# A change to a kernel

A Trainium2 kernel in Tile. Each change is traced through the code before it is run; then its result is given, and at the end why.

## The inputs

From the reference program:

~~~python
D_MODEL = 1024
BATCH = 1
SEQ = 1024
DEPTH = 1
CHUNK = 64
D_POOL = D_MODEL // 2
POOL_WINDOWS = (2, 4, 8, 16)
POOL_GROUPS = len(POOL_WINDOWS)
POOL_GC = D_POOL // POOL_GROUPS
D_MLSTM = D_MODEL // 2
N_HEADS = 4
HEAD_DIM = D_MLSTM // N_HEADS
CONV_K = 4
N_GROUPS = 4
EXPERTS_PER_GROUP = 8
N_EXPERTS = N_GROUPS * EXPERTS_PER_GROUP
TOP_K = 2
D_EXPERT = D_MODEL // 2
MOE_BLOCK = 128
EPS = 1e-6
SPLIT_SIZES = (D_POOL, D_MLSTM, D_MLSTM, D_MLSTM, D_MLSTM, N_HEADS, N_HEADS, D_MODEL, D_MODEL)
N_IN = sum(SPLIT_SIZES)
kernel_name = "hybrid_pool_mlstm_hmoe_block"
_drawn_inputs = setup_inputs
def setup_inputs(seed: int = 0) -> dict:
    key = jax.random.key(seed)
    ks = jax.random.split(key, 24)
    nrm = jax.random.normal
    f32 = jnp.float32
    x = nrm(ks[0], (BATCH, SEQ, D_MODEL), f32)
    g_mix = 1.0 + 0.1 * nrm(ks[1], (DEPTH, D_MODEL), f32)
    w_in = nrm(ks[2], (DEPTH, D_MODEL, N_IN), f32) * D_MODEL ** -0.5
    b_i = 0.1 * nrm(ks[3], (DEPTH, N_HEADS), f32)
    b_f = jnp.linspace(3.0, 6.0, N_HEADS, dtype=f32)[None] + 0.1 * nrm(ks[4], (DEPTH, N_HEADS), f32)
    b_if = jnp.concatenate([b_i, b_f], axis=-1)
    conv_q = nrm(ks[5], (DEPTH, CONV_K, D_MLSTM), f32) * CONV_K ** -0.5
    conv_k = nrm(ks[6], (DEPTH, CONV_K, D_MLSTM), f32) * CONV_K ** -0.5
    g_head = 1.0 + 0.1 * nrm(ks[7], (DEPTH, D_MLSTM), f32)
    w_pool = nrm(ks[8], (DEPTH, POOL_GROUPS, POOL_GC, POOL_GC), f32) * POOL_GC ** -0.5
    pool_scale = 1.0 + 0.1 * nrm(ks[9], (DEPTH, D_POOL), f32)
    w_br_a = nrm(ks[10], (DEPTH, D_POOL, D_MODEL), f32) * D_POOL ** -0.5
    w_br_b = nrm(ks[11], (DEPTH, D_MLSTM, D_MODEL), f32) * D_MLSTM ** -0.5
    w_out = nrm(ks[12], (DEPTH, D_MODEL, D_MODEL), f32) * D_MODEL ** -0.5
    g_ffn = 1.0 + 0.1 * nrm(ks[13], (DEPTH, D_MODEL), f32)
    w_rg = nrm(ks[14], (DEPTH, D_MODEL, N_GROUPS), f32) * D_MODEL ** -0.5
    b_rg = 0.01 * nrm(ks[15], (DEPTH, N_GROUPS), f32)
    w_re = nrm(ks[16], (DEPTH, D_MODEL, N_EXPERTS), f32) * D_MODEL ** -0.5
    b_re = 0.01 * nrm(ks[17], (DEPTH, N_EXPERTS), f32)
    w_e_gate = nrm(ks[18], (DEPTH, N_EXPERTS, D_MODEL, D_EXPERT), f32) * D_MODEL ** -0.5
    w_e_up = nrm(ks[19], (DEPTH, N_EXPERTS, D_MODEL, D_EXPERT), f32) * D_MODEL ** -0.5
    w_e_down = nrm(ks[20], (DEPTH, N_EXPERTS, D_EXPERT, D_MODEL), f32) * D_EXPERT ** -0.5
    g_final = 1.0 + 0.1 * nrm(ks[21], (D_MODEL,), f32)
    return {"x": x, "g_mix": g_mix, "w_in": w_in, "b_if": b_if, "conv_q": conv_q,
            "conv_k": conv_k, "g_head": g_head, "w_pool": w_pool, "pool_scale": pool_scale,
            "w_br_a": w_br_a, "w_br_b": w_br_b, "w_out": w_out, "g_ffn": g_ffn,
            "w_rg": w_rg, "b_rg": b_rg, "w_re": w_re, "b_re": b_re, "w_e_gate": w_e_gate,
            "w_e_up": w_e_up, "w_e_down": w_e_down, "g_final": g_final}
def setup_inputs(seed=0):
    import zlib
    import numpy as np
    out = dict(_drawn_inputs(seed))
    spreads = {}
    factors = {'b_rg': 42.114, 'b_re': 6.237}
    for name, (base, spread) in spreads.items():
        noise = np.random.default_rng([zlib.crc32(name.encode()), seed]).standard_normal(out[name].shape)
        drawn = base * np.exp(spread * noise) if base else spread * noise
        out[name] = __import__('jax').numpy.asarray(drawn.astype(out[name].dtype))
    for name, factor in factors.items():
        out[name] = (out[name] * factor).astype(out[name].dtype)
    return out
~~~

## The kernel

This version passes the check below. Parts that the changes do not touch are left out, as marked.

~~~python
from contextlib import ExitStack
import concourse.bass as bass
import concourse.tile as tile
from concourse import mybir
from concourse.bass import ds
from concourse.masks import make_identity
from concourse._compat import with_exitstack
F32 = mybir.dt.float32
F32R = mybir.dt.float32r
BF = mybir.dt.bfloat16
I32 = mybir.dt.int32
U32 = mybir.dt.uint32
AF = mybir.ActivationFunctionType
OP = mybir.AluOpType
AX = mybir.AxisListType
P = 128
S = 1024
D = 1024
KT = D // P
TT = S // P
HS = 512
TH = HS // P
DP = 512
H = 4
DH = 128
NE = 32
NG = 4
EG = 8
FE = 512
# ... lines 30 to 34 left out
def kernel_body(
    ctx: ExitStack, tc: tile.TileContext,
    x, g_mix, w_in, b_if, conv_q, conv_k, g_head, w_pool, pool_scale, w_br_a, w_br_b, w_out,
    g_ffn, w_rg, b_rg, w_re, b_re, w_gate, w_up, w_down, g_final, out, dbg=None,
):
    nc = tc.nc
    dbg = dbg or (lambda name, ap: None)
    PSUM = bass.MemoryType.PSUM
    xf = x.rearrange("b s d -> (b s) d")
    of = out.rearrange("b s d -> (b s) d")
    w_in = w_in[0]
    w_br_a, w_br_b, w_out = w_br_a[0], w_br_b[0], w_out[0]
    w_gate, w_up, w_down = w_gate[0], w_up[0], w_down[0]
    cp = ctx.enter_context(tc.tile_pool(name="cp", bufs=1))
    dram = ctx.enter_context(tc.tile_pool(name="dram", bufs=1, space=bass.MemoryType.DRAM))
    xtd = dram.tile([S, D], F32, name="xtd")
    x1d = dram.tile([S, D], F32, name="x1d")
    yd = dram.tile([2 * S, D], F32, name="yd")
    def bcast(row, n):
        return bass.AP(tensor=row.tensor, offset=row.offset, ap=[[0, P], [1, n]])
    identf = cp.tile([P, P], F32, name="identf")
    iotaf = cp.tile([P, P], F32, name="iotaf")
    pcol = cp.tile([P, 1], F32, name="pcol")
    gates = cp.tile([P, TT, 2], F32, name="gates")
# ... lines 59 to 61 left out
    dst = cp.tile([P, NE], I32, name="dst")
    nov_i = cp.tile([1, 1], I32, name="nov_i")
    etab = cp.tile([P, 16], F32, name="etab")
    btab = cp.tile([P, 16], F32, name="btab")
    etab_i = cp.tile([1, 16], I32, name="etab_i")
    dn = ctx.enter_context(ExitStack())
    cd = dn.enter_context(tc.tile_pool(name="cd", bufs=1))
# ... lines 69 to 79 stand in the diff
        return pp.tile(shape, F32, name=name, tag="acc", bufs=4)
    def mps(shape, name):
        return pp.tile(shape, F32, name=name, tag="mps", bufs=4)
    xr = [t4([P, D], F32, f"xr{t}") for t in range(2)]
    gmixb = cd.tile([P, D], F32, name="gmixb", tag="gb", bufs=2)
    nc.sync.dma_start(xr[0], xf[0:P])
# ... lines 86 to 95 stand in the diff
    iota_i = t2([P, P], I32, "iota_i")
# ... lines 97 to 106 stand in the diff
        nc.vector.tensor_copy(identb, identf)
        nc.vector.tensor_scalar(maskn, jp, 0.0, NEG, op0=OP.is_lt, op1=OP.mult)
        nc.vector.tensor_scalar(ustrict, jp, 0.0, None, op0=OP.is_gt)
        nc.vector.tensor_copy(iotaf, iota_i)
        nc.vector.tensor_copy(pcol, pcol_i)
        for n, sr in ((0, conv_q), (1, conv_k)):
            nc.sync.dma_start(chv[16 * n:16 * n + 16], sr[0].rearrange("j (c p) -> (j c) p", p=P))
        nc.sync.dma_start(chv[32:36], pool_scale[0].rearrange("(c p) -> c p", p=P))
        nc.sync.dma_start(chv[36:44], g_ffn[0].rearrange("(c p) -> c p", p=P))
        nc.sync.dma_start(gheadb, bcast(g_head[0], DP))
        tpc = mps([P, 44], "tpc")
        nc.tensor.transpose(tpc, chv, identf[0:44, 0:44])
        nc.vector.tensor_scalar(chn[:, 0:32], tpc[:, 0:32], 0.5, None, op0=OP.mult)
        nc.vector.tensor_copy(chn[:, 32:44], tpc[:, 32:44])
        nc.sync.dma_start(wpl_r, w_pool[0].rearrange("g c d -> c g d"))
        split(wpl_h, wpl_l, wpl_r)
# ... lines 123 to 140 stand in the diff
    nc.gpsimd.memset(enc, 0.0)
    tp1 = cd.tile([P, TT], F32, name="tp1")
    for t in range(TT):
        nc.gpsimd.memset(tp1[:, t:t + 1], float(t + 1))
# ... lines 145 to 151 stand in the diff
        ti = sm.tile(shape, I32, name=pool_name + "i", tag="ni" + str(shape[1]))
        if fast:
            nc.scalar.activation(y, v, AF.Sqrt)
            nc.vector.reciprocal(y, y)
        else:
            nc.vector.tensor_single_scalar(ti, v.bitcast(I32), 1, op=OP.logical_shift_right)
            nc.vector.tensor_scalar(y.bitcast(I32), ti, -1, 0x5F3759DF, op0=OP.mult, op1=OP.add)
        n = 1 if fast else 3
        for it in range(n):
            nc.vector.tensor_tensor(a, y, y, op=OP.mult)
            nc.vector.scalar_tensor_tensor(a, a, -0.5, v, op0=OP.mult, op1=OP.mult)
            nc.vector.scalar_tensor_tensor(out_ap if it == n - 1 else y, a, 1.5, y, op0=OP.add, op1=OP.mult)
    def split(hi, lo, src):
        nc.scalar.activation(hi, src, AF.Copy)
        nc.vector.tensor_tensor(lo, src, hi.bitcast(F32), op=OP.subtract)
# ... lines 167 to 181 stand in the diff
        nc.tensor.matmul(o, al, bh, start=False, stop=last)
    st = {}
    man = ctx.enter_context(ExitStack())
    man.enter_context(tc.manual_schedule(engines={mybir.EngineType.PE}))
    def p0(hf, t):
# ... lines 187 to 201 left out
        ss = sm.tile([P, 1], F32, name=f"ss{g}", tag="ss")
        nc.scalar.activation(xn, xt, AF.Square, accum_out=ss)
        rs = sm.tile([P, 1], F32, name=f"rs{g}", tag="rs")
# ... lines 205 to 207 left out
        for i in range(2):
            tp = mps([P, 4, P], f"htp{g}{i}")
            for k in range(4):
                kk = 4 * i + k
                nc.tensor.transpose(tp[:, k, :], xn[:, kk * P:(kk + 1) * P], identf)
            split(st["hh", hf][i][:, :, t * P:(t + 1) * P], st["hl", hf][i][:, :, t * P:(t + 1) * P], tp)
    def zT(hf, o, piece):
        wh, wl = piece
        hh, hl = st["hh", hf], st["hl", hf]
# ... lines 217 to 226 stand in the diff
            split(ifh[:, :, 32 * a:32 * a + 4], ifl[:, :, 32 * a:32 * a + 4], raw[:, :, 4 * a:4 * a + 4])
        ifp = acc([P, HS], f"ifp{hf}")
        zT(hf, ifp, (ifh, ifl))
        i_s = t2([H, HS], F32, f"i_s{hf}")
        f_s = t2([H, HS], F32, f"f_s{hf}")
        nc.scalar.activation(i_s, ifp[0:H], AF.Identity, bias=bi[:, 0:1])
        nc.scalar.activation(f_s, ifp[32:32 + H], AF.Identity, bias=bi[:, 1:2])
# ... lines 234 to 237 left out
        nc.vector.scalar_tensor_tensor(f_s, f_s, 0.0, e_s, op0=OP.min, op1=OP.subtract)
        b_s = t2([H, HS], F32, f"b_s{hf}")
        for c in range(TH):
            cs = slice(c * P, (c + 1) * P)
# ... lines 242 to 251 stand in the diff
        for c in range(TH):
            cs = slice(c * P, (c + 1) * P)
            mp_ = mprev if c == 0 else m_s[:, c * P - 1:c * P]
            nc.vector.tensor_scalar(rows[32:32 + H, cs], r_s[:, cs], mp_, None, op0=OP.add)
            nc.vector.tensor_scalar(rows[96:96 + H, cs], rows[0:H, cs], r_s[:, (c + 1) * P - 1:(c + 1) * P],
                                    None, op0=OP.add)
        nc.vector.tensor_copy(mprev, m_s[:, HS - 1:HS])
        st["rows"], st["r"] = rows, r_s
    def u_cols(hf):
        rows = st["rows"]
# ... lines 262 to 281 stand in the diff
        if n == 0 and h == 0:
            st["qk"] = [blk([P, H, HS], F32, f"q{hf}"), blk([P, H, HS], F32, f"k{hf}")]
        o = acc([P, HS], f"z{hf}{n}{h}")
        zT(hf, o, wcol(w_in, C_Q + (n * H + h) * P, KT, f"wq{hf}{n}{h}"))
        zt = t2([P, HS + 3], F32, f"zt{hf}{n}{h}")
        zi = n * H + h
        nc.gpsimd.tensor_copy(zt[:, 0:3], zhist[:, zi, :])
# ... lines 289 to 300 left out
    def u_vo(hf, n, ch):
# ... lines 302 to 308 left out
        hh, hl = st["hh", hf], st["hl", hf]
        c0 = C_V if n == 0 else C_O
        o = [acc([P, 2, 256], f"vo{hf}{n}{ch}{i}") for i in range(2)]
        for kh in range(2):
            wh, wl = wpiece(
# ... lines 314 to 333 left out
        cs = slice(c * P, (c + 1) * P)
# ... lines 335 to 357 left out
            nc.vector.tensor_tensor(kw, ktp, st["wst"][:, c, :][:, :, None].to_broadcast([P, H, P]), op=OP.mult)
            st["kw", c] = kw
    def ml_b(hf, c):
        g = hf * TH + c
        cs = slice(c * P, (c + 1) * P)
        qT, kT = st["qk"]
        v1, wint, dec, pm = st["v1"], st["wint"], st["dec"], st["pm", c]
        C_prev = st.get("C")
        nm = m2([P, H, 130], f"nm{g}")
        for h2 in range(2):
# ... lines 368 to 379 left out
            if g:
                nc.vector.tensor_tensor(nm[:, hs2, 0:129], nm[:, hs2, 0:129], itp[:, :, 0:129], op=OP.add)
            else:
# ... lines 383 to 389 stand in the diff
                    h = 2 * h2 + i
                    nc.tensor.matmul(cps[:, i, 0:129], kw[:, h, :], v1[:, c, h, 0:129], start=True, stop=True)
                for i in range(2):
                    h = 2 * h2 + i
                    if g:
                        nc.vector.scalar_tensor_tensor(C_new[:, h, 0:129], C_prev[:, h, 0:129], dec[:, c, h:h + 1],
                                                       cps[:, i, 0:129], op0=OP.mult, op1=OP.add)
# ... lines 397 to 418 stand in the diff
        for h in range(H):
            nc.vector.tensor_scalar(hm[:, h, :], nm[:, h, 0:P], mv[:, h, 0:1], sc[:, h:h + 1],
                                    op0=OP.subtract, op1=OP.mult)
        nc.vector.tensor_tensor(hm, hm, st["go"][:, c, :].rearrange("p (h e) -> p h e", e=P), op=OP.mult)
        st["hm", c] = hm
    def ml_c(hf, c):
        g = hf * TH + c
        cs = slice(c * P, (c + 1) * P)
# ... lines 427 to 465 left out
        wh, wl = piece
# ... lines 467 to 470 left out
    def u_ga(hf, c):
# ... lines 472 to 479 left out
        yo = acc([P, HS], f"ya{hf}{c}")
        branch(yo, st["bp"], c % 2, st["plh"], st["pll"])
        nc.vector.scalar_tensor_tensor(st["ma", c // 4][:, c % 4, :], th, 1.0, yo, op0=OP.add, op1=OP.mult)
    def u_gb(hf, c):
# ... lines 484 to 492 left out
        yo = acc([P, HS], f"yb{hf}{c}")
        branch(yo, st["bp"], c % 2, st["hmh"], st["hml"])
        mt = t2([P, HS], F32, f"mt{hf}{c}")
        nc.vector.scalar_tensor_tensor(mt, th, 1.0, yo, op0=OP.add, op1=OP.mult)
        nc.vector.tensor_tensor(mt, mt, st["ma", c // 4][:, c % 4, :], op=OP.add)
        split(st["mgh", c // 4][:, c % 4, :], st["mgl", c // 4][:, c % 4, :], mt)
    def p4_start(hf):
        st["gffn"] = cd.tile([P, D], F32, name=f"gffnb{hf}", tag="gb", bufs=2)
# ... lines 501 to 508 left out
        st["x1"] = [x1p[t // 2][:, t % 2, :] for t in range(TH)]
        for t in range(TH):
            g = hf * TH + t
            nc.sync.dma_start(st["x1"][t], xf[g * P:(g + 1) * P])
        st["ssq"] = sm.tile([P, TH, 2], F32, name=f"ssq{hf}", tag="ssq", bufs=1)
    def finish(hf, t, ch, o):
        g = hf * TH + t
# ... lines 516 to 522 stand in the diff
    def rt_tr(hf, t, k2):
        g = hf * TH + t
        if k2 == 0:
            st["xT", t] = t4([P, KT, P], F32, f"xqT{g}")
        tp = mps([P, 4, P], f"xtp{g}{k2}")
        for k in range(4):
            nc.tensor.transpose(tp[:, k, :], st["x1"][t][:, (4 * k2 + k) * P:(4 * k2 + k + 1) * P], identf)
# ... lines 530 to 537 left out
    def wo_stream(ch, kk):
        if kk == 0:
            st["oo"] = [acc([P, 512], f"wo0{ch}{t}") for t in range(TH)]
        wh, wl = wpiece(wo_src(ch, kk), [2, 512], f"wo{ch}{kk}")
# ... lines 542 to 550 left out
    def wo_load(ch):
        woh = [blk([P, 4, 512], F32R, f"woh{ch}{i}") for i in range(2)]
        wol = [blk([P, 4, 512], F32R, f"wol{ch}{i}") for i in range(2)]
        for kk in range(4):
            rw = wp.tile([P, 2, 512], F32, name=f"wor{ch}{kk}", tag="raw", bufs=3)
# ... lines 556 to 575 left out
        rs = sm.tile([P, TH], F32, name=f"frs{hf}", tag="frs", bufs=1)
# ... lines 577 to 613 left out
    def rt_rank(hf):
        hg = slice(hf * TH, hf * TH + TH)
        rs, lg, g8, e8, ef, eh, both = st["rt"]
# ... lines 617 to 631 left out
        if hf == 0:
            for t in range(TH):
                nc.vector.tensor_tensor(prevsum, prevsum, both[:, t, :], op=OP.add)
    def rt_xq(hf):
        rs = st["rt"][0]
# ... lines 637 to 643 stand in the diff
        rs, lg, g8, e8, ef, eh, both = st["rt"]
        ng = sm.tile([P, TH, 4], F32, name=f"ng{hf}", tag="ng", bufs=1)
        ge = sm.tile([P, TH, NG], F32, name=f"ge{hf}", tag="ge", bufs=1)
        nc.vector.tensor_tensor(ge, lg[:, :, 4:8], b3(g8[:, :, 0:1], [P, TH, NG]), op=OP.subtract)
        nc.scalar.activation(ge, ge, AF.Exp)
        nc.vector.reduce_sum(ng[:, :, 0:1], ge, axis=AX.X)
        nc.vector.tensor_tensor(ng[:, :, 1:2], e8[:, :, 1:2], e8[:, :, 0:1], op=OP.subtract)
        nc.scalar.activation(ng[:, :, 1:2], ng[:, :, 1:2], AF.Exp)
        nc.vector.scalar_tensor_tensor(ng[:, :, 0:1], ng[:, :, 1:2], 1.0, ng[:, :, 0:1], op0=OP.add, op1=OP.mult)
        nc.vector.reciprocal(ng[:, :, 0:1], ng[:, :, 0:1])
        nc.vector.tensor_tensor(ng[:, :, 1:2], ng[:, :, 1:2], ng[:, :, 0:1], op=OP.mult)
        nc.vector.tensor_tensor(ng[:, :, 2:3], ng[:, :, 0:1], ng[:, :, 1:2], op=OP.add)
        nc.vector.tensor_tensor(ng[:, :, 3:4], ef[:, :, 0:1], ef[:, :, 1:2], op=OP.is_lt)
        nc.vector.tensor_tensor(ng[:, :, 0:1], ng[:, :, 0:1], ng[:, :, 1:2], op=OP.subtract)
# ... lines 658 to 663 stand in the diff
    for t in range(TH):
        p0(0, t)
    late_consts()
    for hf in range(2):
# ... lines 668 to 709 left out
        if hf == 0:
            for ch in range(2):
                for kk in range(4):
                    wo_stream(ch, kk)
                    if kk % 2:
# ... lines 715 to 723 stand in the diff
                if t:
                    rt_tr(1, t - 1, 1)
# ... lines 726 to 728 left out
            rt_top(1)
            rt_rank(1)
# ... lines 731 to 747 stand in the diff
    idp = mps([P, 3, NE], "idp")
    for n in range(2 * TT):
        nc.tensor.matmul(idp.rearrange("p a e -> p (a e)"), ohr[:, n // 2, n % 2, :],
                         enc[:, n // 2, n % 2, :, :].rearrange("p a e -> p (a e)"),
                         start=n == 0, stop=n == 2 * TT - 1)
    decode(idp, NE, src, dst, sm, "id")
    cnp = mps([P, NE], "cnp")
# ... lines 755 to 800 stand in the diff
            tp = mq.tile([P, 4, P], F32, name=f"tp{e}{k2}", tag="tr", bufs=2)
# ... lines 802 to 931 stand in the diff
def kernel(**inputs):
    import numpy as _np
# ... lines 934 to 939 left out
    for name in _INS:
        a = _np.ascontiguousarray(inputs[name])
        arrays[f"in_{name}_dram"] = a
        args.append(nc.dram_tensor(f"in_{name}_dram", a.shape, _mybir.dt.from_np(a.dtype), kind="ExternalInput").ap())
    for i, (shape, dtype) in enumerate(_OUTS):
        dt = _mybir.dt.from_np(_np.dtype(dtype))
        args.append(nc.dram_tensor(f"out_{i}_dram", shape, dt, kind="ExternalOutput").ap())
# ... lines 947 to 950 left out
~~~

## The check

Each version is built for the chip and then run in the instruction-level simulator with its race detector on. The run must end, and the outputs must be finite and agree with the reference within bounds. A version can fail by a data race, a semaphore race, a deadlock, NaN or inf, wrong values, a read of memory that it has not written, or a refusal by the build. The simulator fills memory that was never written with NaN and refuses most reads of bytes that still belong to an earlier tile. Tile gives a tile its slot at its first write; tiles of one tag take their slots in the order in which the code first writes them, while other ready work may be reordered; a deadlock over slots is found when the kernel is built.

## Change 1, to the kernel above

~~~diff
--- before.py
+++ after.py
@@ -69,11 +69,13 @@
     b8 = dn.enter_context(tc.tile_pool(name="b8", bufs=12))
     wp = dn.enter_context(tc.tile_pool(name="wp", bufs=2))
     sm = dn.enter_context(tc.tile_pool(name="sm", bufs=2))
+    phs = ctx.enter_context(ExitStack())
+    ph = phs.enter_context(tc.tile_pool(name="ph", bufs=1, side="right"))
     pp = dn.enter_context(tc.tile_pool(name="pp", bufs=1, space=PSUM))
     def blk(shape, dt, name):
         return b8.tile(shape, dt, name=name, tag="b8")
     def t2(shape, dt, name):
-        return sm.tile(shape, dt, name=name, tag="t2", bufs=6)
+        return ph.tile(shape, dt, name=name, tag="t2", bufs=6)
     def t4(shape, dt, name):
         return sm.tile(shape, dt, name=name, tag="t4", bufs=4)
     def acc(shape, name):
@@ -86,10 +88,10 @@
     nc.sync.dma_start(gmixb, bcast(g_mix[0], D))
     nc.sync.dma_start(xr[1], xf[P:2 * P])
     make_identity(nc, identf)
-    identb = cd.tile([P, P], BF, name="identb")
+    identb = ph.tile([P, P], BF, name="identb")
     jp = t2([P, P], I32, "jp")
     nc.gpsimd.iota(jp, pattern=[[1, P]], base=0, channel_multiplier=-1)
-    maskn = cd.tile([P, P], BF, name="maskn")
+    maskn = ph.tile([P, P], BF, name="maskn")
     ustrict = cd.tile([P, P], BF, name="ustrict")
     onesb = cd.tile([P, P], BF, name="onesb")
     nc.gpsimd.memset(onesb, 1.0)
@@ -97,10 +99,10 @@
     nc.gpsimd.iota(iota_i, pattern=[[1, P]], base=0, channel_multiplier=0)
     pcol_i = cd.tile([P, 1], I32, name="pcol_i")
     nc.gpsimd.iota(pcol_i, pattern=[[0, 1]], base=0, channel_multiplier=1)
-    gheadb = cd.tile([P, DP], F32, name="gheadb")
+    gheadb = ph.tile([P, DP], F32, name="gheadb")
     chn = cd.tile([P, 44], F32, name="chn")
-    chv = cd.tile([44, P], F32, name="chv")
-    bi = cd.tile([H, 2], F32, name="bi")
+    chv = ph.tile([44, P], F32, name="chv")
+    bi = ph.tile([H, 2], F32, name="bi")
     wr = cd.tile([P, KT, NG + NE], F32, name="wr")
     brb = cd.tile([P, NG + NE], F32, name="brb")
     def late_consts():
@@ -123,18 +125,18 @@
         nc.vector.tensor_scalar(gheadb, gheadb, 0.5, None, op0=OP.mult)
     for n in range(2):
         nc.sync.dma_start(bi[:, n:n + 1], b_if[0, n * H:(n + 1) * H].rearrange("(h o) -> h o", o=1))
-    rcnt = cd.tile([P, 4, 16], F32, name="rcnt")
+    rcnt = ph.tile([P, 4, 16], F32, name="rcnt")
     def late_consts2():
         for g in range(4):
             nc.vector.tensor_scalar(rcnt[:, g, :], iotaf[:, 0:16], 1.0, float(2 ** (g + 1)), op0=OP.add, op1=OP.min)
         nc.vector.reciprocal(rcnt, rcnt)
-    rst = cd.tile([H, P], F32, name="rst")
+    rst = ph.tile([H, P], F32, name="rst")
     nc.vector.memset(rst, 1.0)
-    zhist = cd.tile([P, 8, 3], F32, name="zhist")
+    zhist = ph.tile([P, 8, 3], F32, name="zhist")
     nc.gpsimd.memset(zhist, 0.0)
-    uhist = cd.tile([P, 4, 16], F32, name="uhist")
+    uhist = ph.tile([P, 4, 16], F32, name="uhist")
     nc.gpsimd.memset(uhist, 0.0)
-    mprev = cd.tile([H, 1], F32, name="mprev")
+    mprev = ph.tile([H, 1], F32, name="mprev")
     nc.gpsimd.memset(mprev, 0.0)
     ohr = cd.tile([P, TT, 2, P], BF, name="ohr")
     enc = cd.tile([P, TT, 2, 3, NE], BF, name="enc")
@@ -145,7 +147,7 @@
     prevsum = cd.tile([P, NE], BF, name="prevsum")
     nc.gpsimd.memset(prevsum, 0.0)
     def m2(shape, name):
-        return sm.tile(shape, F32, name=name, tag="m2", bufs=5)
+        return ph.tile(shape, F32, name=name, tag="m2", bufs=5)
     def rsqrt(out_ap, v, shape, pool_name, fast=False):
         y = sm.tile(shape, F32, name=pool_name + "y", tag="ny" + str(shape[1]))
         a = sm.tile(shape, F32, name=pool_name + "a", tag="na" + str(shape[1]))
@@ -167,15 +169,15 @@
     def wpiece(src, shape, name):
         raw = wp.tile([P] + shape, F32, name=name + "r", tag="raw", bufs=3)
         nc.sync.dma_start(raw, src)
-        hi = wp.tile([P] + shape, F32R, name=name + "h", tag="whi", bufs=2)
-        lo = wp.tile([P] + shape, F32R, name=name + "l", tag="wlo", bufs=2)
+        hi = ph.tile([P] + shape, F32R, name=name + "h", tag="whi", bufs=2)
+        lo = ph.tile([P] + shape, F32R, name=name + "l", tag="wlo", bufs=2)
         split(hi, lo, raw)
         return hi, lo
     def wcol(w, c0, nk, name):
         return wpiece(w.rearrange("(k p) c -> p k c", p=P)[:, :, c0:c0 + P], [nk, P], name)
-    wpl_r = sm.tile([P, 4, P], F32, name="wplr", tag="t2", bufs=6)
-    wpl_h = cd.tile([P, 4, P], F32R, name="wpl_h")
-    wpl_l = cd.tile([P, 4, P], F32R, name="wpl_l")
+    wpl_r = t2([P, 4, P], F32, "wplr")
+    wpl_h = ph.tile([P, 4, P], F32R, name="wpl_h")
+    wpl_l = ph.tile([P, 4, P], F32R, name="wpl_l")
     def mm3(o, ah, al, bh, bl, first, last):
         nc.tensor.matmul(o, ah, bh, start=first, stop=False)
         nc.tensor.matmul(o, ah, bl, start=False, stop=False)
@@ -217,10 +219,10 @@
         for k in range(KT):
             mm3(o, wh[:, k, :], wl[:, k, :], hh[k // 4][:, k % 4, :], hl[k // 4][:, k % 4, :], k == 0, k == KT - 1)
     def u_if(hf):
-        raw = wp.tile([P, KT, 8], F32, name=f"ifr{hf}", tag="ifr", bufs=1)
+        raw = ph.tile([P, KT, 8], F32, name=f"ifr{hf}", tag="ifr", bufs=1)
         nc.sync.dma_start(raw, w_in.rearrange("(k p) c -> p k c", p=P)[:, :, C_I:C_I + 8])
-        ifh = wp.tile([P, KT, P], F32R, name=f"ifh{hf}", tag="whi", bufs=2)
-        ifl = wp.tile([P, KT, P], F32R, name=f"ifl{hf}", tag="wlo", bufs=2)
+        ifh = ph.tile([P, KT, P], F32R, name=f"ifh{hf}", tag="whi", bufs=2)
+        ifl = ph.tile([P, KT, P], F32R, name=f"ifl{hf}", tag="wlo", bufs=2)
         nc.gpsimd.memset(ifh.bitcast(F32), 0.0)
         nc.gpsimd.memset(ifl.bitcast(F32), 0.0)
         for a in range(2):
@@ -242,10 +244,10 @@
             nc.vector.tensor_tensor_scan(b_s[:, cs], rst, f_s[:, cs], 0.0, op0=OP.mult, op1=OP.add)
         m_s = t2([H, HS], F32, f"m_s{hf}")
         nc.vector.tensor_tensor_scan(m_s, f_s, i_s, mprev, op0=OP.add, op1=OP.max)
-        rows = cd.tile([P, HS], F32, name=f"rows{hf}", tag="rows")
+        rows = ph.tile([P, HS], F32, name=f"rows{hf}", tag="rows")
         if hf == 0:
             nc.gpsimd.memset(rows, 0.0)
-        r_s = cd.tile([H, HS], F32, name=f"r_s{hf}", tag="r_s")
+        r_s = ph.tile([H, HS], F32, name=f"r_s{hf}", tag="r_s")
         nc.vector.tensor_sub(rows[0:H], i_s, b_s)
         nc.vector.tensor_sub(r_s, b_s, m_s)
         nc.vector.tensor_scalar(rows[64:64 + H], m_s, -1.0, None, op0=OP.mult)
@@ -262,20 +264,20 @@
         ctp = mps([P, TH, P], f"ctp{hf}")
         for c in range(TH):
             nc.tensor.transpose(ctp[:, c, :], rows[:, c * P:(c + 1) * P], identf)
-        acol = cd.tile([P, TH, H], F32, name=f"acol{hf}", tag="acol")
+        acol = ph.tile([P, TH, H], F32, name=f"acol{hf}", tag="acol")
         nc.vector.tensor_copy(acol, ctp[:, :, 0:H])
-        ecol = cd.tile([P, TH, 68], F32, name=f"ecol{hf}", tag="ecol")
+        ecol = ph.tile([P, TH, 68], F32, name=f"ecol{hf}", tag="ecol")
         nc.scalar.activation(ecol, ctp[:, :, 32:100], AF.Exp)
-        wst = cd.tile([P, TH, H], F32, name=f"wst{hf}", tag="wst")
+        wst = ph.tile([P, TH, H], F32, name=f"wst{hf}", tag="wst")
         nc.vector.tensor_scalar(wst, ecol[:, :, 64:68], DH ** -0.5, None, op0=OP.mult)
-        wint = cd.tile([P, TH, H], F32, name=f"wint{hf}", tag="wint")
+        wint = ph.tile([P, TH, H], F32, name=f"wint{hf}", tag="wint")
         nc.vector.tensor_copy(wint, ecol[:, :, 0:H])
         st["acol"], st["ecol"], st["wst"], st["wint"] = acol, ecol, wst, wint
     def u_dec(hf):
         decp = mps([P, TH * H], f"decp{hf}")
         nc.tensor.matmul(decp, identf[:, P - 1:P].to_broadcast([P, P]), st["wint"].rearrange("p c h -> p (c h)"),
                          start=True, stop=True)
-        dec = cd.tile([P, TH, H], F32, name=f"dec{hf}", tag="dec")
+        dec = ph.tile([P, TH, H], F32, name=f"dec{hf}", tag="dec")
         nc.vector.tensor_copy(dec.rearrange("p c h -> p (c h)"), decp)
         st["dec"] = dec
     def u_qk(hf, n, h):
@@ -383,7 +385,7 @@
                 nc.vector.tensor_copy(nm[:, hs2, 0:129], itp[:, :, 0:129])
         if g < TT - 1:
             kw = st["kw", c]
-            C_new = sm.tile([P, H, 130], F32, name=f"C{g}", tag="C")
+            C_new = ph.tile([P, H, 130], F32, name=f"C{g}", tag="C", bufs=2)
             for h2 in range(2):
                 cps = mps([P, 2, 256], f"cps{g}{h2}")
                 for i in range(2):
@@ -397,22 +399,22 @@
                     else:
                         nc.vector.tensor_copy(C_new[:, h, 0:129], cps[:, i, 0:129])
             st["C"] = C_new
-        sb = sm.tile([P, H, 6], F32, name=f"st{g}", tag="st")
-        mv = sm.tile([P, H, 2], F32, name=f"mv{g}", tag="mv")
+        sb = ph.tile([P, H, 6], F32, name=f"st{g}", tag="st", bufs=2)
+        mv = ph.tile([P, H, 2], F32, name=f"mv{g}", tag="mv", bufs=2)
         for h in range(H):
             nc.vector.bn_stats(sb[:, h, :], nm[:, h, 0:P])
         for h in range(H):
             nc.vector.bn_aggr(mv[:, h, :], sb[:, h, :])
         nq = nm[:, :, P:P + 1]
-        den = sm.tile([P, H, 1], F32, name=f"den{g}", tag="den")
+        den = ph.tile([P, H, 1], F32, name=f"den{g}", tag="den", bufs=2)
         nc.vector.scalar_tensor_tensor(den, nq, -1.0, nq, op0=OP.mult, op1=OP.max)
         nc.vector.tensor_tensor(den, den, st["ecol"][:, c, 32:36][:, :, None], op=OP.max)
         nc.vector.reciprocal(den, den)
-        vr = sm.tile([P, H], F32, name=f"vr{g}", tag="vr")
+        vr = ph.tile([P, H], F32, name=f"vr{g}", tag="vr", bufs=2)
         nc.vector.tensor_tensor(vr, mv[:, :, 1], den[:, :, 0], op=OP.mult)
         nc.vector.tensor_tensor(vr, vr, den[:, :, 0], op=OP.mult)
         nc.vector.tensor_scalar(vr, vr, EPS, None, op0=OP.add)
-        sc = sm.tile([P, H], F32, name=f"sc{g}", tag="sc")
+        sc = ph.tile([P, H], F32, name=f"sc{g}", tag="sc", bufs=2)
         rsqrt(sc, vr, [P, H], f"l{g}")
         nc.vector.tensor_tensor(sc, sc, den[:, :, 0], op=OP.mult)
         hm = m2([P, H, P], f"hm{g}")
@@ -516,7 +518,7 @@
         x1 = st["x1"][t]
         xs = x1[:, ch * 512:(ch + 1) * 512]
         nc.vector.scalar_tensor_tensor(xs, o, 0.5, xs, op0=OP.mult, op1=OP.add)
-        sq = t2([P, 512], F32, f"fsq{g}{ch}")
+        sq = sm.tile([P, 512], BF, name=f"fsq{g}{ch}", tag="fsq")
         nc.scalar.activation(sq, xs, AF.Square, accum_out=st["ssq"][:, t, ch:ch + 1])
         if ch == 1:
             nc.sync.dma_start(x1d[g * P:(g + 1) * P], x1)
@@ -637,7 +639,11 @@
         for t in range(TH):
             g = hf * TH + t
             xq = t4([P, D], F32, f"xq{g}")
-            nc.vector.scalar_tensor_tensor(xq, st["x1"][t], rs[:, t:t + 1], st["gffn"], op0=OP.mult, op1=OP.mult)
+            for c in range(2):
+                cs = slice(c * 512, (c + 1) * 512)
+                nc.vector.scalar_tensor_tensor(
+                    xq[:, cs].rearrange("p (k q) -> p k q", k=4), st["x1"][t][:, cs].rearrange("p (q k) -> p k q", k=4),
+                    rs[:, t:t + 1], st["gffn"][:, cs].rearrange("p (q k) -> p k q", k=4), op0=OP.mult, op1=OP.mult)
             nc.sync.dma_start(xtd[g * P:(g + 1) * P], xq)
     def rt_gate(hf):
         hg = slice(hf * TH, hf * TH + TH)
@@ -658,6 +664,22 @@
         nc.vector.tensor_tensor(ng[:, :, 0:1], ng[:, :, 0:1], ng[:, :, 3:4], op=OP.mult)
         nc.vector.tensor_tensor(gates[:, hg, 0:1], ng[:, :, 0:1], ng[:, :, 1:2], op=OP.add)
         nc.vector.tensor_tensor(gates[:, hg, 1:2], ng[:, :, 2:3], gates[:, hg, 0:1], op=OP.subtract)
+    R1, R2 = 7, 8
+    raws, pieces = {}, {}
+    def rawslot(n, shape, name):
+        if n % (R1 + R2) < R1:
+            return r1.tile(shape, F32, name=name, tag="raw", bufs=R1)
+        return mp.tile(shape, F32, name=name, tag="raw", bufs=R2)
+    def load(n):
+        e, c = divmod(n, 6)
+        if c < 4:
+            w = w_gate if c < 2 else w_up
+            srcap = w[e, (c % 2) * 512:(c % 2) * 512 + 512, :].rearrange("(p k) f -> p k f", k=4)
+            raws[n] = rawslot(n, [P, 4, FE], f"rw{n}")
+        else:
+            srcap = w_down[e, (c - 4) * 256:(c - 4) * 256 + 256, :].rearrange("(p k) f -> p k f", k=2)
+            raws[n] = rawslot(n, [P, 2, D], f"rw{n}")
+        nc.sync.dma_start(raws[n], srcap)
     def run(*calls):
         for c in calls:
             c[0](*c[1:])
@@ -715,9 +737,13 @@
                         p0(1, 2 * ch + kk // 2)
         else:
             wo_load(0)
+            phs.close()
+            r1 = ctx.enter_context(tc.tile_pool(name="r1", bufs=1, side="right", reuse_waits="tile"))
             for t in range(TH):
                 wo_tile(0, t)
             wo_load(1)
+            for n in range(R1):
+                load(n)
             for t in range(TH):
                 wo_tile(1, t)
                 rt_tr(1, t, 0)
@@ -731,17 +757,15 @@
             rt_xq(1)
             rt_gate(1)
     both = st["rt"][6]
-    man.close()
     dbg("x1", x1d)
     dbg("eids", eids)
     dbg("ranks", ranks)
     dbg("gates", gates)
     def decode(idp, n, src, dst, pool, name):
-        f = pool.tile([P, 3, n], F32, name=name + "f", tag="idf")
+        f = pool.tile([P, 3, n], F32, name=name + "f", tag="idf", bufs=1)
         nc.vector.tensor_scalar(f[:, 0, :], idp[:, 1, :], 0.0, BIG, op0=OP.is_equal, op1=OP.mult)
         nc.vector.scalar_tensor_tensor(f[:, 1, :], idp[:, 1, :], float(P), f[:, 0, :], op0=OP.mult, op1=OP.add)
-        nc.vector.tensor_tensor(f[:, 1, :], idp[:, 0, :], f[:, 1, :], op=OP.add)
-        nc.vector.tensor_scalar(f[:, 1, :], f[:, 1, :], -float(P), None, op0=OP.add)
+        nc.vector.scalar_tensor_tensor(f[:, 1, :], idp[:, 0, :], -float(P), f[:, 1, :], op0=OP.add, op1=OP.add)
         nc.vector.tensor_copy(src, f[:, 1, :])
         nc.vector.scalar_tensor_tensor(f[:, 2, :], idp[:, 2, :], float(S), f[:, 1, :], op0=OP.mult, op1=OP.add)
         nc.vector.tensor_copy(dst, f[:, 2, :])
@@ -755,46 +779,42 @@
     nc.tensor.matmul(cnp, onesb, prevsum, start=True, stop=False)
     for t in range(TH):
         nc.tensor.matmul(cnp, onesb, both[:, t, :], start=False, stop=t == TH - 1)
-    nbi = sm.tile([P, NE], I32, name="nbi", tag="nbi")
-    nc.vector.tensor_scalar(nbi, cnp, float(P - 1), None, op0=OP.add)
-    nc.vector.tensor_single_scalar(nbi, nbi, 7, op=OP.arith_shift_right)
-    nbf = sm.tile([P, NE], F32, name="nbf", tag="nbf")
-    nc.vector.tensor_scalar(nbf, nbi, -1.0, 0.0, op0=OP.add, op1=OP.max)
-    ones32 = sm.tile([P, NE], F32, name="ones32", tag="ones32")
-    nc.vector.memset(ones32, 1.0)
-    cum = sm.tile([P, NE], F32, name="cum", tag="cum")
-    nc.vector.tensor_tensor_scan(cum, ones32, nbf, 0.0, op0=OP.mult, op1=OP.add)
-    nc.vector.tensor_copy(nov_i, cum[0:1, NE - 1:NE])
-    for n in range(16):
-        le = sm.tile([P, NE], F32, name=f"le{n}", tag="le")
-        nc.vector.tensor_scalar(le, cum, float(n), None, op0=OP.is_le)
-        nc.vector.reduce_sum(etab[:, n:n + 1], le, axis=AX.X)
-        nc.vector.tensor_tensor(le, le, cum, op=OP.mult)
-        nc.vector.reduce_max(btab[:, n:n + 1], le, axis=AX.X)
-    nc.vector.tensor_tensor(btab, iotaf[:, 0:16], btab, op=OP.subtract)
-    nc.vector.tensor_scalar(btab, btab, 1.0, float(P), op0=OP.add, op1=OP.mult)
-    nc.vector.tensor_scalar(etab_i, etab[0:1, :], float(NE - 1), None, op0=OP.min)
+    cnt = cp.tile([P, NE], F32, name="cnt")
+    nc.vector.tensor_copy(cnt, cnp)
     dn.close()
     mo = ctx.enter_context(ExitStack())
     mp = mo.enter_context(tc.tile_pool(name="mp", bufs=1, reuse_waits="tile"))
-    mq = mo.enter_context(tc.tile_pool(name="mq", bufs=1, space=PSUM))
+    mq = mo.enter_context(tc.tile_pool(name="mq", bufs=1, space=PSUM, reuse_waits="tile"))
+    def moe_consts():
+        nbi = mp.tile([P, NE], I32, name="nbi")
+        nc.vector.tensor_scalar(nbi, cnt, float(P - 1), None, op0=OP.add)
+        nc.vector.tensor_single_scalar(nbi, nbi, 7, op=OP.arith_shift_right)
+        nbf = mp.tile([P, NE], F32, name="nbf")
+        nc.vector.tensor_scalar(nbf, nbi, -1.0, 0.0, op0=OP.add, op1=OP.max)
+        ones32 = mp.tile([P, NE], F32, name="ones32")
+        nc.vector.memset(ones32, 1.0)
+        cum = mp.tile([P, NE], F32, name="cum")
+        nc.vector.tensor_tensor_scan(cum, ones32, nbf, 0.0, op0=OP.mult, op1=OP.add)
+        nc.vector.tensor_copy(nov_i, cum[0:1, NE - 1:NE])
+        for n in range(16):
+            le = mp.tile([P, NE], F32, name=f"le{n}", tag="le")
+            nc.vector.tensor_scalar(le, cum, float(n), None, op0=OP.is_le)
+            nc.vector.reduce_sum(etab[:, n:n + 1], le, axis=AX.X)
+            nc.vector.tensor_tensor(le, le, cum, op=OP.mult)
+            nc.vector.reduce_max(btab[:, n:n + 1], le, axis=AX.X)
+        nc.vector.tensor_tensor(btab, iotaf[:, 0:16], btab, op=OP.subtract)
+        nc.vector.tensor_scalar(btab, btab, 1.0, float(P), op0=OP.add, op1=OP.mult)
+        nc.vector.tensor_scalar(etab_i, etab[0:1, :], float(NE - 1), None, op0=OP.min)
     NX = 3
     xgs = [mp.tile([P, D], F32, name=f"xg{n}") for n in range(NX)]
     for n in range(NX):
         nc.gpsimd.memset(xgs[n], 0.0)
-    def mwpiece(srcap, shape, name):
-        raw = mp.tile([P] + shape, F32, name=name + "r", tag="raw", bufs=8)
-        nc.sync.dma_start(raw, srcap)
-        hi = mp.tile([P] + shape, F32R, name=name + "h", tag="whi", bufs=3)
-        lo = mp.tile([P] + shape, F32R, name=name + "l", tag="wlo", bufs=3)
-        split(hi, lo, raw)
-        return hi, lo
-    scat = []
-    for e in range(NE):
-        xg = xgs[e % NX]
-        nc.gpsimd.indirect_dma_start(out=xg, out_offset=None, in_=xtd,
+    def gather(e):
+        nc.gpsimd.indirect_dma_start(out=xgs[e % NX], out_offset=None, in_=xtd,
                                      in_offset=bass.IndirectOffsetOnAxis(ap=src[:, e:e + 1], axis=0),
                                      bounds_check=S - 1, oob_is_err=False)
+    def xtrans(e):
+        xg = xgs[e % NX]
         xh = mp.tile([P, KT, P], F32R, name=f"xh{e}", tag="xh", bufs=2)
         xl = mp.tile([P, KT, P], F32R, name=f"xl{e}", tag="xl", bufs=2)
         for k2 in range(2):
@@ -802,130 +822,190 @@
             for k in range(4):
                 nc.tensor.transpose(tp[:, k, :], xg[:, (4 * k2 + k) * P:(4 * k2 + k + 1) * P], identf)
             split(xh[:, 4 * k2:4 * k2 + 4, :], xl[:, 4 * k2:4 * k2 + 4, :], tp)
-        ps = []
-        for n, w in ((0, w_gate), (1, w_up)):
-            o = mq.tile([P, FE], F32, name=f"gu{e}{n}", tag="gu", bufs=4)
-            for c in range(2):
-                wh, wl = mwpiece(w[e, c * 512:(c + 1) * 512, :].rearrange("(k p) f -> p k f", p=P), [4, FE], f"w{e}{n}{c}")
-                for k in range(4):
-                    mm3(o, xh[:, 4 * c + k, :], xl[:, 4 * c + k, :], wh[:, k, :], wl[:, k, :],
-                        c == 0 and k == 0, c == 1 and k == 3)
-            ps.append(o)
+        st["x", e] = (xh, xl)
+    def piece(n, half):
+        if half == 0 and n + R1 + R2 < 6 * NE:
+            load(n + R1 + R2)
+        rw = raws[n]
+        hi = mp.tile([P, 1024], F32R, name=f"wh{n}{half}", tag="whi", bufs=4)
+        lo = mp.tile([P, 1024], F32R, name=f"wl{n}{half}", tag="wlo", bufs=4)
+        sl = rw.rearrange("p k f -> p (k f)")[:, half * 1024:(half + 1) * 1024]
+        split(hi, lo, sl)
+        return hi, lo
+    def gate_up(e, n):
+        xh, xl = st["x", e]
+        o = mq.tile([P, FE], F32, name=f"gu{e}{n}", tag="gu", bufs=4)
+        for c in range(2):
+            for half in range(2):
+                wh, wl = piece(6 * e + 2 * n + c, half)
+                for k in range(2):
+                    kk = 4 * c + 2 * half + k
+                    fs = slice(k * FE, (k + 1) * FE)
+                    mm3(o, xh[:, kk, :], xl[:, kk, :], wh[:, fs], wl[:, fs], kk == 0, kk == KT - 1)
+        return o
+    def glu(e, og, ou):
         hd = mp.tile([P, FE], F32, name=f"hd{e}", tag="hd", bufs=2)
-        nc.scalar.activation(hd, ps[0], AF.Silu)
-        nc.vector.tensor_tensor(hd, hd, ps[1], op=OP.mult)
+        nc.scalar.activation(hd, og, AF.Silu)
+        hp = mp.tile([P, 2, 2, P], F32, name=f"hp{e}", tag="hp", bufs=2)
+        nc.vector.tensor_tensor(hp, hd.rearrange("p (c q k) -> p c k q", c=2, k=2),
+                                ou.rearrange("p (c q k) -> p c k q", c=2, k=2), op=OP.mult)
+        st["hp", e] = hp
+    def htrans(e):
+        hp = st["hp", e]
         tp = mq.tile([P, 4, P], F32, name=f"th{e}", tag="tr", bufs=2)
         for k in range(4):
-            nc.tensor.transpose(tp[:, k, :], hd[:, k * P:(k + 1) * P], identf)
+            nc.tensor.transpose(tp[:, k, :], hp[:, k // 2, k % 2, :], identf)
         hh = mp.tile([P, 4, P], F32R, name=f"hh{e}", tag="hh", bufs=2)
         hl = mp.tile([P, 4, P], F32R, name=f"hl{e}", tag="hl", bufs=2)
         split(hh, hl, tp)
+        st["h", e] = (hh, hl)
+    scat = []
+    def down(e):
+        hh, hl = st["h", e]
         yo = [mq.tile([P, 512], F32, name=f"y{e}{n}", tag="yo", bufs=2) for n in range(2)]
         for c in range(2):
-            wh, wl = mwpiece(w_down[e, c * 256:(c + 1) * 256, :].rearrange("(k p) f -> p k f", p=P), [2, D], f"wd{e}{c}")
             for k in range(2):
+                kk = 2 * c + k
+                wh, wl = piece(6 * e + 4 + c, k)
                 for n in range(2):
                     ns = slice(n * 512, (n + 1) * 512)
-                    mm3(yo[n], hh[:, 2 * c + k, :], hl[:, 2 * c + k, :], wh[:, k, ns], wl[:, k, ns],
-                        c == 0 and k == 0, c == 1 and k == 1)
+                    mm3(yo[n], hh[:, kk, :], hl[:, kk, :], wh[:, ns], wl[:, ns], kk == 0, kk == 3)
         ys = mp.tile([P, D], F32, name=f"ys{e}", tag="ys", bufs=2)
-        nc.scalar.activation(ys[:, 0:512], yo[0], AF.Copy)
-        nc.vector.tensor_copy(ys[:, 512:D], yo[1])
+        for n in range(2):
+            nc.scalar.activation(ys[:, n * 512:(n + 1) * 512], yo[n], AF.Copy)
+        return ys
+    def scatter(e, ys):
         sc = nc.gpsimd.indirect_dma_start(out=yd, out_offset=bass.IndirectOffsetOnAxis(ap=dst[:, e:e + 1], axis=0),
                                           in_=ys, in_offset=None, bounds_check=2 * S - 1, oob_is_err=False)
         for o_ in scat:
             tc.declare_no_dep(sc.ins, o_.ins, reason="rows of other slots")
         scat.append(sc)
-    mo.close()
-    ov = ctx.enter_context(ExitStack())
-    op_ = ov.enter_context(tc.tile_pool(name="ovp", bufs=1))
-    oq = ov.enter_context(tc.tile_pool(name="ovq", bufs=1, space=PSUM))
+        return sc
+    for n in range(R1, R1 + R2):
+        load(n)
+    gather(0)
+    gather(1)
+    xtrans(0)
+    zs, ylo, lo_reads = [], [], []
+    for e in range(NE):
+        if e + 2 < NE:
+            gather(e + 2)
+        if e == NE - 2:
+            gfb = rawslot(6 * NE + 2 * TH, [P, D], "gfb")
+            nc.sync.dma_start(gfb, bcast(g_final, D))
+            for t in range(TH):
+                z = rawslot(6 * NE + t, [P, 2, D], f"z{t}")
+                nc.sync.dma_start(z, x1d[2 * t * P:(2 * t + 2) * P].rearrange("(a p) d -> p a d", p=P))
+                zs.append(z)
+        if e == NE - 1:
+            for t in range(TH):
+                yl = rawslot(6 * NE + TH + t, [P, 2, D], f"yl{t}")
+                lo_reads.append(nc.sync.dma_start(yl, yd[2 * t * P:(2 * t + 2) * P].rearrange("(a p) d -> p a d", p=P)))
+                ylo.append(yl)
+        og = gate_up(e, 0)
+        ou = gate_up(e, 1)
+        glu(e, og, ou)
+        if e + 1 < NE:
+            xtrans(e + 1)
+        htrans(e)
+        ys = down(e)
+        sc = scatter(e, ys)
+        if e == 0:
+            moe_consts()
+    for r_ in lo_reads:
+        tc.declare_no_dep(sc.ins, r_.ins, reason="the last expert is no token's lower one")
+    man.close()
+    def z_lo(t):
+        for a in range(2):
+            nc.vector.scalar_tensor_tensor(zs[t][:, a, :], ylo[t][:, a, :], gates[:, 2 * t + a, 0:1], zs[t][:, a, :],
+                                           op0=OP.mult, op1=OP.add)
+    for t in range(TH):
+        z_lo(t)
     nov = nc.values_load(nov_i[0:1, 0:1], min_val=0, max_val=16)
     with tc.For_i(0, nov, 1) as it:
-        ebs = op_.tile([P, 2], F32, name="ebs")
+        ebs = mp.tile([P, 2], F32, name="ebs")
         nc.vector.tensor_copy(ebs[:, 0:1], etab[:, ds(it, 1)])
         nc.vector.tensor_copy(ebs[:, 1:2], btab[:, ds(it, 1)])
-        em = op_.tile([P, TT, 2], F32, name="em")
+        em = mp.tile([P, TT, 2], F32, name="em")
         nc.vector.tensor_scalar(em, eids, ebs[:, 0:1], None, op0=OP.is_equal)
-        rk = op_.tile([P, TT, 2], F32, name="rk")
+        rk = mp.tile([P, TT, 2], F32, name="rk")
         nc.vector.tensor_scalar(rk, ranks, ebs[:, 1:2], None, op0=OP.subtract)
-        oidp = oq.tile([P, 3, 1], F32, name="oidp")
+        oidp = mq.tile([P, 3, 1], F32, name="oidp", tag="tr", bufs=2)
         for n in range(2 * TT):
-            oh = op_.tile([P, P], BF, name="oh", bufs=2)
+            oh = mp.tile([P, P], BF, name="oh", bufs=2)
             nc.vector.tensor_scalar(oh, iotaf, rk[:, n // 2, n % 2:n % 2 + 1], None, op0=OP.is_equal)
-            en = op_.tile([P, 3], BF, name="en", bufs=2)
+            en = mp.tile([P, 3], BF, name="en", bufs=2)
             emn = em[:, n // 2, n % 2:n % 2 + 1]
             nc.vector.tensor_tensor(en[:, 0:1], emn, pcol, op=OP.mult)
             nc.vector.tensor_scalar(en[:, 1:2], emn, float(n // 2 + 1), None, op0=OP.mult)
             nc.vector.tensor_scalar(en[:, 2:3], emn, float(n % 2), None, op0=OP.mult)
             nc.tensor.matmul(oidp.rearrange("p a e -> p (a e)"), oh, en, start=n == 0, stop=n == 2 * TT - 1)
-        osrc = op_.tile([P, 1], I32, name="osrc")
-        odst = op_.tile([P, 1], I32, name="odst")
-        decode(oidp, 1, osrc, odst, op_, "oid")
-        xg = op_.tile([P, D], F32, name="oxg")
+        osrc = mp.tile([P, 1], I32, name="osrc")
+        odst = mp.tile([P, 1], I32, name="odst")
+        decode(oidp, 1, osrc, odst, mp, "oid")
+        xg = mp.tile([P, D], F32, name="oxg", tag="ys", bufs=2)
         nc.vector.memset(xg, 0.0)
         nc.gpsimd.indirect_dma_start(out=xg, out_offset=None, in_=xtd,
                                      in_offset=bass.IndirectOffsetOnAxis(ap=osrc[:, 0:1], axis=0),
                                      bounds_check=S - 1, oob_is_err=False)
-        xT = op_.tile([P, KT, P], F32, name="oxT")
+        xT = mp.tile([P, KT, P], F32, name="oxT", tag="xh", bufs=2)
         for k2 in range(2):
-            tp = oq.tile([P, 4, P], F32, name="otp")
+            tp = mq.tile([P, 4, P], F32, name="otp", tag="tr", bufs=2)
             for k in range(4):
                 nc.tensor.transpose(tp[:, k, :], xg[:, (4 * k2 + k) * P:(4 * k2 + k + 1) * P], identf)
             nc.vector.tensor_copy(xT[:, 4 * k2:4 * k2 + 4, :], tp)
         er = nc.sync.value_load(etab_i[0:1, ds(it, 1)], min_val=0, max_val=NE - 1)
         ps = []
         for n, w in ((0, w_gate), (1, w_up)):
-            o = oq.tile([P, FE], F32, name=f"ogu{n}")
+            o = mq.tile([P, FE], F32, name=f"ogu{n}", tag="gu", bufs=4)
             for c in range(2):
-                wt = op_.tile([P, 4, FE], F32, name="owt", bufs=2)
-                nc.sync.dma_start(wt, w[ds(er, 1), c * 512:(c + 1) * 512, :].rearrange("o (k p) f -> p (o k) f", p=P))
+                wt = r1.tile([P, 4, FE], F32, name="owt", tag="raw", bufs=R1)
+                nc.sync.dma_start(wt, w[ds(er, 1), c * 512:(c + 1) * 512, :].rearrange("o (p k) f -> p (o k) f", k=4))
                 for k in range(4):
                     nc.tensor.matmul(o, xT[:, 4 * c + k, :], wt[:, k, :], start=c == 0 and k == 0, stop=c == 1 and k == 3)
             ps.append(o)
-        hd = op_.tile([P, FE], F32, name="ohd")
+        hd = mp.tile([P, FE], F32, name="ohd", tag="hd", bufs=2)
         nc.scalar.activation(hd, ps[0], AF.Silu)
-        nc.vector.tensor_tensor(hd, hd, ps[1], op=OP.mult)
-        tp = oq.tile([P, 4, P], F32, name="otp")
+        hp = mp.tile([P, 2, 2, P], F32, name="ohp", tag="hp", bufs=2)
+        nc.vector.tensor_tensor(hp, hd.rearrange("p (c q k) -> p c k q", c=2, k=2),
+                                ps[1].rearrange("p (c q k) -> p c k q", c=2, k=2), op=OP.mult)
+        tp = mq.tile([P, 4, P], F32, name="otp", tag="tr", bufs=2)
         for k in range(4):
-            nc.tensor.transpose(tp[:, k, :], hd[:, k * P:(k + 1) * P], identf)
-        hT = op_.tile([P, 4, P], F32, name="ohT")
+            nc.tensor.transpose(tp[:, k, :], hp[:, k // 2, k % 2, :], identf)
+        hT = mp.tile([P, 4, P], F32, name="ohT", tag="hh", bufs=2)
         nc.vector.tensor_copy(hT, tp)
-        yo = [oq.tile([P, 512], F32, name=f"oy{n}") for n in range(2)]
+        yo = [mq.tile([P, 512], F32, name=f"oy{n}", tag="yo", bufs=2) for n in range(2)]
         for c in range(2):
-            wt = op_.tile([P, 2, D], F32, name="owd", bufs=2)
-            nc.sync.dma_start(wt, w_down[ds(er, 1), c * 256:(c + 1) * 256, :].rearrange("o (k p) f -> p (o k) f", p=P))
+            wt = r1.tile([P, 2, D], F32, name="owd", tag="raw", bufs=R1)
+            nc.sync.dma_start(wt, w_down[ds(er, 1), c * 256:(c + 1) * 256, :].rearrange("o (p k) f -> p (o k) f", k=2))
             for k in range(2):
                 for n in range(2):
                     nc.tensor.matmul(yo[n], hT[:, 2 * c + k, :], wt[:, k, n * 512:(n + 1) * 512],
                                      start=c == 0 and k == 0, stop=c == 1 and k == 1)
-        ys = op_.tile([P, D], F32, name="oys")
+        ys = mp.tile([P, D], F32, name="oys", tag="ys", bufs=2)
         for n in range(2):
             nc.vector.tensor_copy(ys[:, n * 512:(n + 1) * 512], yo[n])
         nc.gpsimd.indirect_dma_start(out=yd, out_offset=bass.IndirectOffsetOnAxis(ap=odst[:, 0:1], axis=0),
                                      in_=ys, in_offset=None, bounds_check=2 * S - 1, oob_is_err=False)
-    ov.close()
-    fp = ctx.enter_context(tc.tile_pool(name="fp", bufs=1))
+        for t in range(TH):
+            nc.sync.dma_start(zs[t], x1d[2 * t * P:(2 * t + 2) * P].rearrange("(a p) d -> p a d", p=P))
+            nc.sync.dma_start(ylo[t], yd[2 * t * P:(2 * t + 2) * P].rearrange("(a p) d -> p a d", p=P))
+            z_lo(t)
     sm = ctx.enter_context(tc.tile_pool(name="smf", bufs=3))
-    gfb = fp.tile([P, D], F32, name="gfb")
-    nc.sync.dma_start(gfb, bcast(g_final, D))
+    yhi = ylo
+    for t in range(TH):
+        nc.sync.dma_start(yhi[t], yd[S + 2 * t * P:S + (2 * t + 2) * P].rearrange("(a p) d -> p a d", p=P))
     for g in range(TT):
-        rs_ = slice(g * P, (g + 1) * P)
-        xa = fp.tile([P, D], F32, name=f"fx{g}", tag="fx", bufs=3)
-        nc.sync.dma_start(xa, x1d[rs_])
-        for j in range(2):
-            yj = fp.tile([P, D], F32, name=f"fy{g}{j}", tag=f"fy{j}", bufs=3)
-            nc.sync.dma_start(yj, yd[j * S + g * P:j * S + (g + 1) * P])
-            nc.vector.scalar_tensor_tensor(xa, yj, gates[:, g, j:j + 1], xa, op0=OP.mult, op1=OP.add)
-        sq = fp.tile([P, D], F32, name=f"fq{g}", tag="fq", bufs=2)
+        xa = zs[g // 2][:, g % 2, :]
+        yj = yhi[g // 2][:, g % 2, :]
+        nc.vector.scalar_tensor_tensor(xa, yj, gates[:, g, 1:2], xa, op0=OP.mult, op1=OP.add)
         ss = sm.tile([P, 1], F32, name=f"os{g}", tag="ss")
-        nc.scalar.activation(sq, xa, AF.Square, accum_out=ss)
+        nc.scalar.activation(yj, xa, AF.Square, accum_out=ss)
         nc.vector.tensor_scalar(ss, ss, 1.0 / D, EPS, op0=OP.mult, op1=OP.add)
         rs = sm.tile([P, 1], F32, name=f"ors{g}", tag="rs")
-        rsqrt(rs, ss, [P, 1], f"on{g}")
-        ot = fp.tile([P, D], F32, name=f"ot{g}", tag="ot", bufs=3)
-        nc.vector.scalar_tensor_tensor(ot, xa, rs, gfb, op0=OP.mult, op1=OP.mult)
-        nc.sync.dma_start(of[rs_], ot)
+        rsqrt(rs, ss, [P, 1], f"on{g}", fast=True)
+        nc.vector.scalar_tensor_tensor(yj, xa, rs, gfb, op0=OP.mult, op1=OP.mult)
+        nc.sync.dma_start(of[g * P:(g + 1) * P], yj)
 _INS = ['x', 'g_mix', 'w_in', 'b_if', 'conv_q', 'conv_k', 'g_head', 'w_pool', 'pool_scale', 'w_br_a', 'w_br_b',
         'w_out', 'g_ffn', 'w_rg', 'b_rg', 'w_re', 'b_re', 'w_e_gate', 'w_e_up', 'w_e_down', 'g_final']
 _OUTS = [((1, 1024, 1024), 'float32')]
~~~

### Trace

1. Hunks in order.
- `ph` opens on the right side; `t2`, `m2`, `whi`, `wlo`, `C`, `rows` and many constants move into it.
- `finish` writes its square to a bf16 `fsq` tile.
- `rt_xq` writes `xq` with columns permuted.
- `rawslot` and `load` add a 15-deep weight ring, 7 slots in `r1` and 8 in `mp`.
- `phs.close()` comes before `r1` opens.
- `man.close()` moves behind the expert loop.
- `decode` fuses one add; the count goes to `cnt`, and `moe_consts` runs later.
- The expert loop is split into functions and weights are read as `(p k)`.
- `ylo` is read early, and one dependency is dropped.
- The overflow loop and the tail reuse the `mp`, `mq` and `r1` tiles.

2. Uses of `ph` after its close. In half 1, `finish` was the `t2` user after `wo_load(0)`, and it now takes `sm`. `wpiece` serves `wo_stream`, which runs only at `hf == 0`. `rsqrt` takes `sm`. Parts of `wo_load`, `wo_tile` and the router helpers are left out, so nothing is claimed of those lines. `accum_out` of `fsq` still targets the F32 `ssq`, so the bf16 square is only scratch.

3. Does the permutation agree on both sides? `xq` column c*512 + k*128 + q holds feature c*512 + 4q + k. After transposing block kk = 4c + k, partition q holds feature c*512 + 4q + k. The weight view `"(p k) f -> p k f", k=4` puts row c*512 + 4p + k at (p, k). Half 1, k = 1 gives kk = 4c + 3 and flat offset 1024 + 512, which is k = 3. They agree. `gffn` is permuted by the same view.

4. Down projection. `hp[p, c, k, q]` is hidden column c*256 + 2q + k; `w_down` puts row c*256 + 2p + k at (p, k). `piece(6 * e + 4 + c, k)` takes 1024 columns, exactly one k row of D. The start is kk = 0 and the stop is kk = 3. The overflow body uses the same views, with k=4 and k=2, on the same `xtd`. The operands match. In `glu`, only `ou` is in PSUM, since `hd` is SBUF, so the one-PSUM-input rule for VectorE holds.

5. Ring, first trips. Loads 0..6 go to `r1` and 7..14 to `mp`. `piece(0, 0)` issues `load(15)`, 15 % 15 = 0, into `r1`, before the two splits of `raws[0]` appear in the code. Can this deadlock? Load 15 waits on the release of tile 0, which waits for its splits. Those need only load 0, issued long before, and `whi`/`wlo` slots freed by PE. The splits sit on ScalarE and VectorE, not on the sync queue. No cycle. At n = 90 the load is 105, 105 % 15 = 0, the same pattern. `load(191)` is issued at n = 176, inside expert 29.

6. Ring, tail. At e = 30, `gfb` has index 200, 200 % 15 = 5, so `r1`, and waits for tile 180 to be split in expert 30. The `z` indices 192..195 give 12, 13, 14, 0: three in `mp`, one in `r1`. `mp` then holds 187..191 and three `z` tiles, eight in all. At e = 31 the `yl` indices 196..199 give 1..4, all `r1`, replacing 182..185. `r1` then holds 186, `gfb`, z3 and four `yl`: seven. Nothing later on the sync queue is needed by experts 30 and 31, whose loads are all issued. The tail closes.

7. Overflow body: `owt` and `owd` share `r1`'s `raw` tag. Six slots remain live and the slot of 186 is free. Each weight tile is consumed by its matmuls before the next is first written, so one slot is enough.

8. PSUM: `tr` 2, `gu` 4 and `yo` 2 make 8 banks; `oidp` and `otp` use `tr`, which never needs three live tiles. PE in code order runs `xtrans(e+1)` and then `htrans(e)`; both `tr` tiles are emptied by `split` without PE work. `gather(e + 2)` writes `xgs[(e + 2) % 3]`, last read by `xtrans(e - 1)`, earlier in the code. These hold.

9. Space in the expert phase, bytes per partition. `mp`: raw 65536, `xgs` 12288, xh/xl 16384, whi/wlo 32768, hd 4096, hp 4096, hh/hl 8192, ys 8192, together 151552. Small tiles: 640 for `moe_consts`, and 832 for `ebs`, `em`, `rk`, `oh`, `en`, `osrc`, `odst`, `idf`. `mp` is 153024. `r1` is 57344, giving 210368. Printed `cp` tiles: 512 + 512 + 32 + 64 + 128 + 32 + 192 + 128 = 1600; `eids`, `ranks` and `src`, whose definitions are left out, would bring about 256 if shaped by their use. That gives 212224. `smf` has five 32-byte tags times three, 480: 212704. The Trainium skill's SBUF page gives about 208 KiB usable, 212992. It fits, narrowly.

10. `ph` against `r1`: t2 12672, m2 10400, whi/wlo 16384, C 4160, wpl 4096, gheadb 2048, rows and r_s 4096, plus about 4.2 KB of others, near 58 KB. So `r1`'s 57344 takes about the same place. The remaining `dn` sum cannot be formed.

11. The dropped dependency. `yl` tiles read `yd` rows 0..1023, slot 0. The gate code compares `ef` 0 with `ef` 1 and makes `gates[..., 0]` the lower expert's, so slot 0 is the lower id. Expert 31 can only be the higher one; its scatter touches rows from 1024, and empty rows are out of bounds by `BIG`. Scatters 0..30 stay ordered before the read. The higher half is read later by `yhi`, which keeps its dependency on the last scatter. No byte is shared, although an address-blind detector would object.

12. Does `ylo` read rows nobody has written? If an expert has more than 128 tokens, its overflow rows of `yd` are written only in the `For_i` loop, after the early read. Then the early read meets rows never written, which the simulator fills with NaN, before the loop reloads `zs[t]`, `ylo[t]` and reruns `z_lo(t)`. The last trip sees every row written, so the final values are right, but the early read touches unwritten DRAM. With `nov` = 0 all rows are written. Each expert averages 64 assignments; group bias has spread about 0.42 against logits near 1, so a popular group near 40% gives about 102 per expert. Overflow is possible but not shown. This stays open.

13. Tail. `yj` receives the square after its value entered `xa`, then the output, then the DMA reads it. `fast=True` uses Sqrt, reciprocal and one Newton step; accuracy is sufficient. `decode`'s fused add works on small integers plus `BIG` and has one PSUM input. `cnt` is copied before `dn.close()`.

14. Weighing. The layout, ring, PSUM and ordering close. The riskiest new access is the early `yl` read: against expert 31 it is closed by the slot rule of step 11, and against overflow it stays open. An overflowing draw could make that read meet NaN; the space margin comes next. Neither is certain, so a pass is the forecast.

Verdict before the run: it passes the check (chance of passing: 66 in 100).

### Result

The version deadlocked.

~~~text
DeadlockException: Deadlock detected!
Tile owt_11999 (needed by I-11830, BassTileLoopBlock from kernel.py::925) is waiting for a slot of tag 'raw' of pool 'r1' (bufs=7); only 6 of that tag's slots are held (by gfb_11487, yl0_11656, yl1_11658, yl2_11660, yl3_11662, z3_11495), but this control-flow block can't start until as many are free as its body uses.
If the tiles on a line above must be live at the same time, raise bufs= for their tag or give some of them another tag.
  line 1027, in kernel: with _tile.TileContext(nc) as tc:
~~~

## Why change 1 failed

Another version passed the same check. Against the failing version:

~~~diff
--- before.py
+++ after.py
@@ -959,7 +959,7 @@
         for n, w in ((0, w_gate), (1, w_up)):
             o = mq.tile([P, FE], F32, name=f"ogu{n}", tag="gu", bufs=4)
             for c in range(2):
-                wt = r1.tile([P, 4, FE], F32, name="owt", tag="raw", bufs=R1)
+                wt = mp.tile([P, 4, FE], F32, name="owt", tag="raw", bufs=R2)
                 nc.sync.dma_start(wt, w[ds(er, 1), c * 512:(c + 1) * 512, :].rearrange("o (p k) f -> p (o k) f", k=4))
                 for k in range(4):
                     nc.tensor.matmul(o, xT[:, 4 * c + k, :], wt[:, k, :], start=c == 0 and k == 0, stop=c == 1 and k == 3)
@@ -976,7 +976,7 @@
         nc.vector.tensor_copy(hT, tp)
         yo = [mq.tile([P, 512], F32, name=f"oy{n}", tag="yo", bufs=2) for n in range(2)]
         for c in range(2):
-            wt = r1.tile([P, 2, D], F32, name="owd", tag="raw", bufs=R1)
+            wt = mp.tile([P, 2, D], F32, name="owd", tag="raw", bufs=R2)
             nc.sync.dma_start(wt, w_down[ds(er, 1), c * 256:(c + 1) * 256, :].rearrange("o (p k) f -> p (o k) f", k=2))
             for k in range(2):
                 for n in range(2):
~~~

The overflow loop asks for ring slots that tiles outside it keep. `owt` and `owd` take tag `raw` of `r1` with `bufs=R1`, which is 7.

By code order, `gfb`, `z3` and `yl0` to `yl3` were placed in that ring earlier. None can be released before the loop: its body rewrites and reads `zs[t]` and `ylo[t]`, and the tail after it reads `zs`, `yhi = ylo` and `gfb`. So 7 - 6 = 1 slot is free. The body requests six such tiles per trip, four `owt` and two `owd`.

The deciding rule comes from the message: a control-flow block "can't start until as many are free as its body uses". The exact count is not printed, but one was too few. The loop waits for releases that come only from work in or after it.

Both changed lines move these tiles to `mp` with `bufs=R2`, 8 slots. There `z0`, `z1` and `z2` are the long-lived holders, so 8 - 3 = 5 are free once the weights are consumed, and the loop can start. This removes the cycle itself.

Before the change these loads sat in `op_`, opened after `mo.close()`, with `bufs=2` on each of their tags and sharing no tag with any tile that outlives the loop.

On a chip. The build stops while the instructions are being ordered, so no program exists and nothing reaches a chip.

The trace in hindsight. Step 7 went wrong. It counted correctly that "Six slots remain live", then concluded "so one slot is enough", assuming that the loop's tiles could take the single slot in turn as straight-line code would.

It did not ask what a `For_i` block must have free before it starts. The printed code gave one free slot against six requests in the body, all of whose other holders are used in or after the loop. Step 6's phrase "The tail closes" rested on queue order and left the loop's demand out.

Step 14 then named the early `yl` read as the riskiest access and listed the ring among the things that close. The ring was the fault.

Step 12's doubt about overflow rows read early concerns lines that the repair leaves alone. The passing version has them too, and the check did not report them. No run on a draw with other overflow counts is shown.

To carry over. When a change lets a `tc.For_i` body share a tile tag with tiles that live across the loop, subtract those live tiles from `bufs` and compare the rest with what the body needs free at its start, without assuming that one slot can serve its tiles in turn.
